# A change to a kernel

A Trainium2 kernel in raw Bass. Each change is traced through the code before it is run; then its result is given, and at the end why.

## The inputs

From the reference program:

~~~python
D_MODEL = 1024
BATCH = 1
SEQ = 512
DEPTH = 1
DEC_BATCH = 8
DEC_SEQ = 16
PAST_LEN = 1024
CHUNK = 64
GM_CHUNK = 128
GM_HEADS = 8
GM_HEAD_DIM = 128
GM_WIDTH = GM_HEADS * GM_HEAD_DIM
SSD_HEADS = 16
SSD_HEAD_DIM = 64
SSD_WIDTH = SSD_HEADS * SSD_HEAD_DIM
SSD_GROUPS = 2
SSD_STATE = 128
CONV_W = 4
CONV_DIM = SSD_WIDTH + 2 * SSD_GROUPS * SSD_STATE
D_MIX = GM_WIDTH + SSD_WIDTH
D_IN_PROJ = 2 * GM_WIDTH + SSD_WIDTH + CONV_DIM + SSD_HEADS
D_FF = 2816
N_MOD = 9
EPS = 1e-6
kernel_name = "hymba_gmlp_ssd_macaron_adaln_stream"
_drawn_inputs = setup_inputs
def setup_inputs(seed: int = 0) -> dict:
    key = jax.random.key(seed)
    ks = jax.random.split(key, 25)
    f32 = jnp.float32
    def nrm(k, shape, s):
        return jax.random.normal(k, shape, f32) * s
    dt0 = jnp.exp(jax.random.uniform(ks[17], (DEPTH, SSD_HEADS), f32, math.log(1e-3), math.log(1e-1)))
    return {
        "x_prompt": nrm(ks[0], (BATCH, SEQ, D_MODEL), 1.0),
        "x_sample": nrm(ks[1], (DEC_BATCH, DEC_SEQ, D_MODEL), 1.0),
        "state_ssm": nrm(ks[2], (DEPTH, DEC_BATCH, SSD_HEADS, SSD_HEAD_DIM, SSD_STATE), 0.1),
        "state_conv": nrm(ks[3], (DEPTH, DEC_BATCH, CONV_W - 1, CONV_DIM), 0.5),
        "c_prompt": nrm(ks[4], (BATCH, D_MODEL), 1.0),
        "c_sample": nrm(ks[5], (DEC_BATCH, D_MODEL), 1.0),
        "w_ada": nrm(ks[6], (DEPTH, D_MODEL, N_MOD * D_MODEL), 0.5 * D_MODEL ** -0.5),
        "b_ada": nrm(ks[7], (DEPTH, N_MOD * D_MODEL), 0.02),
        "norm_g": 1.0 + nrm(ks[8], (DEPTH, 3, D_MODEL), 0.02),
        "ffn_w1": nrm(ks[9], (DEPTH, 2, D_MODEL, 2 * D_FF), D_MODEL ** -0.5),
        "ffn_w2": nrm(ks[10], (DEPTH, 2, D_FF, D_MODEL), D_FF ** -0.5),
        "w_in": nrm(ks[11], (DEPTH, D_MODEL, D_IN_PROJ), D_MODEL ** -0.5),
        "gm_norm_g": 1.0 + nrm(ks[12], (DEPTH, GM_WIDTH), 0.02),
        "gm_ws": nrm(ks[13], (DEPTH, GM_HEADS, GM_CHUNK, GM_CHUNK), GM_CHUNK ** -0.5),
        "gm_b": 1.0 + nrm(ks[14], (DEPTH, GM_HEADS, GM_CHUNK), 0.02),
        "conv_w": nrm(ks[15], (DEPTH, CONV_W, CONV_DIM), CONV_W ** -0.5),
        "conv_b": nrm(ks[16], (DEPTH, CONV_DIM), 0.02),
        "dt_bias": dt0 + jnp.log(-jnp.expm1(-dt0)),
        "a_log": jnp.log(jax.random.uniform(ks[18], (DEPTH, SSD_HEADS), f32, 1.0, 16.0)),
        "d_skip": 1.0 + nrm(ks[19], (DEPTH, SSD_HEADS), 0.1),
        "ssd_norm_g": 1.0 + nrm(ks[20], (DEPTH, SSD_WIDTH), 0.02),
        "w_out": nrm(ks[21], (DEPTH, D_MIX, D_MODEL), D_MIX ** -0.5),
        "final_norm_g": 1.0 + nrm(ks[22], (D_MODEL,), 0.02),
        "w_ada_final": nrm(ks[23], (D_MODEL, 2 * D_MODEL), 0.5 * D_MODEL ** -0.5),
        "b_ada_final": nrm(ks[24], (2 * D_MODEL,), 0.02),
    }
def setup_inputs(seed=0):
    import zlib
    import numpy as np
    out = dict(_drawn_inputs(seed))
    spreads = {}
    factors = {'gm_norm_g': 8.398,
     'gm_b': 46.035,
     'd_skip': 5.295,
     'ssd_norm_g': 32.939,
     'final_norm_g': 2.875,
     'b_ada_final': 2.833}
    for name, (base, spread) in spreads.items():
        noise = np.random.default_rng([zlib.crc32(name.encode()), seed]).standard_normal(out[name].shape)
        drawn = base * np.exp(spread * noise) if base else spread * noise
        out[name] = __import__('jax').numpy.asarray(drawn.astype(out[name].dtype))
    for name, factor in factors.items():
        out[name] = (out[name] * factor).astype(out[name].dtype)
    return out
~~~

## The kernel

This version passes the check below. Parts that the changes do not touch are left out, as marked.

~~~python
from contextlib import ExitStack
import concourse.bass as bass
from concourse import mybir
F32 = mybir.dt.float32
F32R = mybir.dt.float32r
ACT = mybir.ActivationFunctionType
ALU = mybir.AluOpType
AX = mybir.AxisListType
P = 128
D_MODEL = 1024
SEQ = 512
DEC_BATCH = 8
# ... lines 13 to 15 left out
BANK = 512
TT = TOK // P
ST = TT - 1
KD = D_MODEL // P
NSTR = 1 + DEC_BATCH
# ... lines 21 to 34 left out
XT_ = D_MODEL // P
# ... lines 36 to 40 left out
EPS = 1e-6
# ... lines 42 to 46 left out
TAIL = NSTR * (CONV_W - 1)
R_NORM, R_FINAL, R_SSDN, R_CW, R_CB = 0, 24, 32, 40, 40 + CONV_W * CT
N_PAR = R_CB + CT
MIX_AT = 4
H0_RING = 4
# ... lines 52 to 57 stand in the diff
CH_DOWN = (CH_PAIR[0] + PARTS[0], CH_PAIR[1] + PARTS[1])
CH_LAST = ADA_MAIN - CH_PAIR[2]
def trunk_program(nc, x_prompt, x_sample, state_ssm, state_conv, c_prompt, c_sample, w_ada, b_ada, norm_g,
# ... lines 61 to 64 left out
    def sb(name, shape, dt=F32, stack=None):
        return (stack or top).enter_context(nc.sbuf_tensor(name, shape, dt))
    def ps(name, cols):
        return top.enter_context(nc.psum_tensor(name, [P, cols], F32))
    def sem(name):
        return top.enter_context(nc.semaphore(name))
# ... lines 71 to 76 left out
    modc = sb("modc", [P, MODT, NSTR])
    gate = sb("gate", [P, 3, KD * GRP])
    par = sb("par", [P, N_PAR])
    ident = sb("ident", [P, P])
# ... lines 81 to 83 left out
    after = sb("after", [P, 2, P])
# ... lines 85 to 88 left out
    tmp = [sb(f"tmp{i}", [P, TOK]) for i in range(2)]
    tms = [sb(f"tms{i}", [P, P]) for i in range(2)]
# ... lines 91 to 106 stand in the diff
    p_row = sb("p_row", [N_PAR, P], stack=reg)
    x_row = [sb(f"x_row{i}", [P, D_MODEL], stack=reg) for i in range(TT)]
    reg.close()
    reg = ExitStack()
    hid_hi = sb("hid_hi", [P, KD * TOK], F32R, reg)
    hid_lo = sb("hid_lo", [P, KD * TOK], F32R, reg)
# ... lines 113 to 121 stand in the diff
    sub = ExitStack()
    bcf = sb("bcf", [P, 4, TOK], stack=sub)
# ... lines 124 to 158 left out
    reg.close()
    reg = ExitStack()
    y_row = sb("y_row", [P, TT, D_MODEL], stack=reg)
    y_fm = [sb(f"y_fm{i}", [P, TOK], stack=reg) for i in range(2)]
    reg.close()
    acc = [ps("acc0", 2 * BANK), ps("acc1", 2 * BANK)]
    pB = ps("pB", 2 * BANK)
    pC = ps("pC", 2 * BANK)
    setup_in = sem("setup_in")
    vecs_in = sem("vecs_in")
    x_in = [sem(f"x_in{i}") for i in range(TT)]
# ... lines 170 to 182 stand in the diff
    w_in_sb = [sem(f"w_in_sb{i}") for i in range(2)]
    whi_done, wlo_done = sem("whi_done"), sem("wlo_done")
# ... lines 185 to 228 left out
    def kxn(w, k, n):
        return w[:, 0:k * n].rearrange("p (k n) -> p k n", n=n)
    def mod40(q, f):
        g = gate[:, q, bass.ds(f * GRP, GRP)]
        return g.rearrange("p (h g) -> p h g", h=2).unsqueeze(3).broadcast_to([P, 2, GRP // 2, DEC_SEQ])
    def by_group(ap3):
# ... lines 235 to 241 stand in the diff
    hout = [rT[:, 0:BANK], ssum[:, 0:BANK]]
    bblk = btm[:, 0:ST, :].rearrange("p c n -> p (c n)")
# ... lines 244 to 259 left out
    U_Z = U_X + CT
# ... lines 261 to 266 left out
    def unit_tiles(n, i=0):
        n += 2 * i if isinstance(i, int) else 0
# ... lines 269 to 281 left out
    class Steps:
        def __init__(self, eng, s):
            self.eng, self.s, self.n, self.i, self.start, self.per = eng, s, 0, None, 0, 0
        def done(self, ins):
            ins.then_inc(self.s, 1)
            self.n += 1
            v = self.n if self.i is None else self.i * self.per + (self.n - self.start * self.per)
# ... lines 289 to 302 left out
    def after_first(i):
        return not isinstance(i, int) or i > 0
# ... lines 305 to 313 left out
    def wait(eng, s, v):
        if not isinstance(v, int) or v > 0:
            eng.wait_ge(s, v)
    block = top.enter_context(nc.Block())
    @block.sync
    def _(sp):
        def first_col(col):
            return col if isinstance(col, int) else sp.snap(col)
        def load_unit(n, i, rows, col):
            col = first_col(col)
            wait(sp, wlo_done, n - 1 + i * 2)
            k = unit_tiles(n, i)
# ... lines 326 to 332 stand in the diff
                n, h0 = part_unit(u0, part), PART0[part]
                def pair(i, n=n, h0=h0, part=part, chunk=None, src=wada, m0=0):
                    if not isinstance(i, int) or n + i > U_F0:
                        load_unit(n, i, w1[a], i * P + h0 * P)
                        load_unit(n + 1, i, w1[a], i * P + (D_FF + h0 * P))
                    if chunk is not None:
                        load_chunk(i, chunk, src, m0)
# ... lines 340 to 345 left out
                elif part == 0:
                    have = kh
                    repeat(sp, None, 0, 0, kh, lambda i: pair(i, chunk=ADA_MAIN, src=wadaf, m0=ADA_MAIN))
# ... lines 349 to 357 left out
        def load_two(n, src, col):
            def two(i):
                for d in range(2):
                    load_unit(n + d, i, src, i * (2 * P) + (col + d * P))
            return two
        def load_first(m):
            sp.dma_start(kxn(ada_raw[m % ADA_RING], KD, ADA_COLS),
                         wada[:, :, m * ADA_COLS:(m + 1) * ADA_COLS]).then_inc(ada_in[m % ADA_RING], 16)
        sp.dma_start(c_row[0:1, :], c_prompt).then_inc(setup_in, 16)
        sp.dma_start(c_row[1:NSTR, :], c_sample).then_inc(setup_in, 16)
        sp.dma_start(b_row[0:N_MOD * KD, :], b_ada[0].rearrange("(r c) -> r c", c=P)).then_inc(setup_in, 16)
        sp.dma_start(b_row[N_MOD * KD:MODT, :], b_ada_final.rearrange("(r c) -> r c", c=P)).then_inc(setup_in, 16)
        for r, src in ((R_NORM, norm_g[0].rearrange("a (r c) -> (a r) c", c=P)),
# ... lines 371 to 374 left out
            sp.dma_start(p_row[r:r + src.shape[0], :], src).then_inc(setup_in, 16)
        for q, src in enumerate((dt_bias, a_log, d_skip)):
            sp.dma_start(vecs[:, q, :], src[0].partition_broadcast(P)).then_inc(vecs_in, 16)
        for c in range(TT):
            src = x_prompt[0, c * P:(c + 1) * P, :] if c < ST else x_sample.rearrange("b t d -> (b t) d")
            sp.dma_start(x_row[c][:, :], src).then_inc(x_in[c], 16)
# ... lines 381 to 390 stand in the diff
        sp.wait_ge(ch_tr, ADA_FIRST)
        sp.wait_ge(xt_tr, TT)
# ... lines 393 to 432 left out
    def _(pool):
# ... lines 434 to 437 left out
        st.done(nc.gpsimd.memset(ident[:, :], 0.0))
        st.done(nc.gpsimd.affine_select(out=ident[:, :], in_=ident[:, :], pattern=[[-1, P]],
                                        compare_op=ALU.not_equal, fill=1.0, base=0, channel_multiplier=1))
# ... lines 441 to 447 stand in the diff
        select(upto[:, :, :], [[0, 2], [1, P]], -1, 0)
        select(after[:, :, :], [[0, 2], [-1, P]], 1, -1)
        for t in (upto, after):
            v = t[:, 1, :].rearrange("p (b t) -> p b t", t=DEC_SEQ)
            select(v, [[-DEC_SEQ, DEC_BATCH], [0, DEC_SEQ]], 1, 0)
# ... lines 453 to 460 stand in the diff
            for f in range(KD):
                t = tms[f % 2]
# ... lines 463 to 467 left out
                for op, q in ((ALU.mult, scale), (ALU.add, shift)):
                    v = modc[:, q + f, 1:NSTR].unsqueeze(2).broadcast_to([P, DEC_BATCH, DEC_SEQ])
# ... lines 470 to 497 left out
    def _(pe):
        mm = nc.tensor.matmul
        def unit(n, i, hi, lo, k_ready, ks=None):
            p, kt = n % 2, unit_tiles(n, i)
            wh, wl = kxn(whi[p], kt, P), kxn(wlo[p], kt, P)
            ks = range(kt) if ks is None else ks
            if ks[0] == 0:
                pe.wait_ge(wlo_done, i * 2 + (n + 1))
                wait(pe, acc_free[p], i + n // 2)
            for k in ks:
                k_ready(k)
                for t, (w, a) in enumerate(((wh, hi), (wh, lo), (wl, hi))):
                    for h in range(2):
                        last = mm(acc[p][:, h * BANK:h * BANK + HALF], w[:, k, :],
# ... lines 512 to 521 left out
        def mean_square(m):
            pe.wait_ge(sq_added, (m + 1) * KD)
            out = acc[0] if m == 0 else pC
            for c in range(TT):
                last = mm(out[:, c:c + 1], ssum[:, c * P:(c + 1) * P], ones_mean[:, 0:1], start=True, stop=True)
            last.then_inc(rms_mm, 1)
        def spread_r(m):
            pe.wait_ge(diag_ready, m + 1)
            for h in range(2):
                last = mm(pC[:, h * BANK:h * BANK + HALF], ones[:, :], sq[:, h * HALF:(h + 1) * HALF],
                          start=True, stop=True)
            last.then_inc(r_mm, 1)
        def to_tokens(out, src, used, v):
            wait(pe, used, v)
            for c in range(TT):
                last = nc.tensor.transpose(out[:, c * P:(c + 1) * P], src[:, c * P:(c + 1) * P], ident[:, :])
            return last
        pe.wait_ge(masks_done, 1)
        pe.wait_ge(c_silu, 1)
        for k in range(KD):
            last = mm(pB[:, k * NSTR:(k + 1) * NSTR], c_sil[0:NSTR, k * P:(k + 1) * P], ident[0:NSTR, 0:NSTR],
                      start=True, stop=True)
        last.then_inc(c_tr, 1)
        mm(pB[:, BANK:BANK + MODT], b_row[0:MODT, :], ident[0:MODT, 0:MODT], start=True, stop=True)
        mm(pB[:, BANK + P:BANK + P + N_PAR], p_row[0:N_PAR, :], ident[0:N_PAR, 0:N_PAR],
           start=True, stop=True).then_inc(par_tr, 1)
        for c in range(TT):
            pe.wait_ge(x_in[c], 16)
            wait(pe, xt_done, c - 1)
            for f in range(KD):
# ... lines 552 to 583 stand in the diff
            if m < ADA_FIRST:
                wait(pe, ch_row, m - 1)
                first_rows(m)
            if m:
                wait(pe, ch_sum, m - 2)
                chunk_cols(0, m - 1, (m - 1) % 2, ada_row[(m - 1) % 2])
        def ffn(u0, m, t0):
            first_one = u0 == U_F0
            for part, kh in enumerate(PARTS):
                n = part_unit(u0, part)
                def pair(i, n=n, chunk=None):
                    first_pair = not after_first(i) and n == u0
                    if first_pair:
                        two_units(n, hn_wait(m))
# ... lines 598 to 604 stand in the diff
                        pe.wait_ge(ch_sum, i + chunk)
                        chunk_cols(i, chunk, 0, srow)
# ... lines 607 to 613 left out
                        pe.wait_ge(hid_ready, have + (kh if k else kh - 1))
                def down(i, n=n + 2 * kh, part=part):
# ... lines 616 to 622 stand in the diff
                        chunk_cols(i, chunk, 0, srow)
                repeat(pe, None, 0, 0, KD // 2, down)
# ... lines 625 to 630 left out
        for j in range(CT):
            last = mm(pB[:, j * 24:(j + 1) * 24], st_row[0:24, j * P:(j + 1) * P], ident[0:24, 0:24],
# ... lines 633 to 635 left out
        def conv_tr_tile(p, i, j, src=None):
            pe.wait_ge(xcv_ready, i * 2 + (j + 1))
            to_tokens(pB, tmp[p] if src is None else src, conv_tr_used, i * 2 + j).then_inc(conv_tr, 1)
# ... lines 639 to 646 left out
        for c in range(TT):
            last = mm(pC[:, c * 32:(c + 1) * 32], sq[96:P, c * P:(c + 1) * P], ident[96:P, 96:P],
# ... lines 649 to 661 left out
        for j in range(CT):
            dst = (acc[(U_Z + 1) % 2][0:TAIL, j * P:(j + 1) * P] if j < 8 else pC[0:TAIL, (j - 8) * P:(j - 7) * P])
            last = mm(dst, tails[:, j, :], ident[:, :], start=True, stop=True)
# ... lines 665 to 667 left out
        for s in range(TT * SSD_G):
            c, g = divmod(s, SSD_G)
            tok = slice(c * P, (c + 1) * P)
            dst = pB[:, s * P:(s + 1) * P] if c < ST else pC[:, BANK + g * P:BANK + (g + 1) * P]
            last = mm(dst, bcf[:, g, tok], bcf[:, SSD_G + g, tok], start=True, stop=True)
# ... lines 673 to 677 left out
        for q, mask in enumerate((upto, after)):
            mm(pC[:, q * nh:q * nh + np_], mask[:, 0, :], dt_a[:, 0:np_], start=True, stop=True)
            mm(pC[:, q * nh + np_:(q + 1) * nh], mask[:, 1, :], dt_a[:, np_:nh], start=True, stop=True)
        mm(pC[:, 2 * nh:3 * nh], ones[:, :], dt_a[:, :], start=True, stop=True)
        for j in range(HP):
            last = mm(pC[:, 3 * nh + j * DEC_BATCH:3 * nh + (j + 1) * DEC_BATCH],
# ... lines 684 to 686 left out
        def seg(s):
            pe.wait_ge(wd_ready, s + 2)
            wait(pe, gexp_done, s)
            for q in range(2):
                last = mm(pB[:, q * BANK:(q + 1) * BANK], after[:, int(s >= ST * SSD_G), :],
                          wd[:, 4 * q:4 * q + 4, :].rearrange("p a b -> p (a b)"), start=True, stop=True)
            last.then_inc(seg_done, 1)
        def within(s):
            pe.wait_ge(g_ready, s + 1)
            wait(pe, y_done, s)
            for h in range(HG):
                last = mm(pC[:, h * HDIM:(h + 1) * HDIM], gd[:, h, :], xdt[:, h * HDIM:(h + 1) * HDIM],
# ... lines 699 to 701 left out
        for s in range(ST * SSD_G):
            c, g = divmod(s, SSD_G)
            seg(s)
            if c:
                pe.wait_ge(hst_ready, s)
                mm(pC[:, BANK:2 * BANK], bcf[:, SSD_G + g, c * P:(c + 1) * P], hst[:, g * BANK:(g + 1) * BANK],
                   start=True, stop=True).then_inc(yo_mm, 1)
            def inner(k, s=s, c=c, g=g):
                if k == KD // 2:
# ... lines 711 to 713 left out
                    else:
                        wait(pe, hst_ready, s)
                    mm(pC[:, BANK:2 * BANK], btm[:, c, g * P:(g + 1) * P], xds, start=True, stop=True
# ... lines 717 to 723 left out
        for j in range(HP):
            last = nc.tensor.transpose(pB[:, j * P:(j + 1) * P], hst[:, j * P:(j + 1) * P], ident[:, :])
        last.then_inc(hout_tr, 1)
        def state_tr(j):
            pe.wait_ge(h0_in[j % H0_RING], 16 * (j // H0_RING + 1))
            wait(pe, h0T_ready, j)
            for b in range(DEC_BATCH):
                last = nc.tensor.transpose(acc_h0[:, b * P:(b + 1) * P], h0s[j % H0_RING][:, b, :], ident[:, :])
# ... lines 732 to 737 left out
        for j in range(HP):
            g, jj = divmod(j, HP // SSD_G)
            pe.wait_ge(bblk_ready, g + 1)
            wait(pe, h1_ready, j)
            for q in range(2):
                last = mm(acc_h1[:, q * BANK:(q + 1) * BANK], xds[:, jj * P:(jj + 1) * P],
                          bblk[:, q * BANK:(q + 1) * BANK], start=True, stop=True)
# ... lines 745 to 751 left out
            for b in range(DEC_BATCH):
                last = mm(pC[:, BANK + jj * P:BANK + (jj + 1) * P], hst[:, b * P:(b + 1) * P], h0T[:, b, :],
# ... lines 754 to 759 left out
        def y_tile(k):
# ... lines 761 to 763 left out
            dst = (pB, pC)[k % 2]
            wait(pe, yz_ready, k - 1)
            for c in range(TT):
                last = nc.tensor.transpose(dst[:, c * P:(c + 1) * P], ytm3[:, c, k * P:(k + 1) * P], ident[:, :])
            last.then_inc(yt_tr, 1)
        def ws_tile(h):
# ... lines 770 to 773 left out
            for dst, src in ((pB, wst), (pC, wsb)):
                last = nc.tensor.transpose(dst[:, h * P:(h + 1) * P], src[:, h, :], ident[:, :])
            if h == 7:
                last.then_inc(ws_tr, 1)
        def mix(h):
            pe.wait_ge(vn_ready, h + 1)
            wait(pe, mix_used, h)
            for c in range(TT):
                last = mm(pC[:, c * P:(c + 1) * P], xadd[:, c * P:(c + 1) * P],
                          wmT[:, int(c == ST), bass.ds(h * P, P)], start=True, stop=True)
            last.then_inc(mix_mm, 1)
        def vu(i):
# ... lines 786 to 788 left out
            to_tokens(pB, tmp[0], vc_ready, i).then_inc(vt_tr, 1)
# ... lines 790 to 797 left out
        to_tokens(pB, tmp[0], vc_ready, 0).then_inc(vt_tr, 1)
# ... lines 799 to 829 left out
    def _(act):
        st = Steps(act, act_step)
        A = nc.scalar.activation
        def hi(n, i=0):
            if isinstance(i, int) and n + 2 * i >= U_END:
# ... lines 835 to 837 left out
            wait(act, unit_done, i * 2 + (n - 1))
            A(whi[p][:, 0:w], wraw[p][:, 0:w], ACT.Copy).then_inc(whi_done, 1)
        def done(n, i=0):
            act.wait_ge(unit_done, i * 2 + (n + 1))
        def rms_root(m):
            act.wait_ge(rms_mm, m + 1)
            A(rcol[:, :], (acc[0] if m == 0 else pC)[:, 0:TT], ACT.Sqrt, bias=eps_t[:, 0:1]).then_inc(rms_sqrt, 1)
        def copy_r(m):
            act.wait_ge(r_mm, m + 1)
            A(split2(rT[:, :]), halves(pC), ACT.Copy).then_inc(rinv_ready, 1)
        def norm(m, hn0, shift, dst=None):
            for f in range(KD):
                b = modc[:, shift + f, 0:1]
                if dst is None:
# ... lines 852 to 854 left out
                    A(hn_hi[:, f * TOK + SEQ:(f + 1) * TOK], tms[f % 2][:, :], ACT.Copy).then_inc(nhi_ready, 1)
                else:
                    act.wait_ge(prod_ready, prod0[0] + f + 1)
                    wait(act, of_tr, f - 1)
                    A(dst[f % 2][:, 0:SEQ], tmp[f % 2][:, 0:SEQ], ACT.Identity, bias=b)
                    act.wait_ge(tms_ready, tms0[0] + f + 1)
                    A(dst[f % 2][:, SEQ:TOK], tms[f % 2][:, :], ACT.Copy).then_inc(of_ready, 1)
# ... lines 862 to 865 left out
        A(c_sil[:, :], c_row[:, :], ACT.Silu).then_inc(c_silu, 1)
        act.wait_ge(vecs_in, 48)
# ... lines 868 to 891 stand in the diff
        def first_row(m):
# ... lines 893 to 899 stand in the diff
                first_square(f)
            first_row(m - 1)
        hi(U_F0)
        rms_root(0)
# ... lines 904 to 914 stand in the diff
            chunk_row(i, m, 0, srow)
        def ffn(u0, t0, squares):
            first_one = u0 == U_F0
            for part, kh in enumerate(PARTS):
# ... lines 919 to 926 stand in the diff
                    wait(act, hid_ready, i + h0)
                    A(split2(silg[:, :]), halves(acc[n % 2]), ACT.Silu).then_inc(acc_free[n % 2], 1)
                    hi(n + 2, i)
                    if chunk is not None:
                        stream_row(i, chunk)
                    evacuated(act, n + 1, i)
                    A(tile(hid_hi, i), hidp[:, :], ACT.Copy).then_inc(hhi_ready, 1)
# ... lines 934 to 937 left out
                    repeat(act, None, 0, have, kh - 1, pair)
                pair(kh - 1, chunk=chunk if have == kh else None)
# ... lines 940 to 947 stand in the diff
                            stream_row(i, chunk)
                        if last and d and isinstance(i, int):
# ... lines 950 to 966 left out
        A(sq[96:P, :].rearrange("p (h x) -> p h x", h=2), halves(acc[U_DT % 2])[96:P], ACT.Copy
          ).then_inc(acc_free[U_DT % 2], 1)
        act.wait_ge(st_tr, 1)
        A(stT[:, :, :], pB[:, 0:CT * 24].rearrange("p (j r) -> p j r", r=24), ACT.Copy).then_inc(st_done, 1)
# ... lines 971 to 975 left out
        def xbc(n, i, j):
# ... lines 977 to 979 left out
            wait(act, conv_done, i * 2 + (j - 1))
            A(xpad[b][:, 3:3 + HALF], acc[p][:, 0:HALF], ACT.Copy)
            A(xpad[b][:, 3 + HALF:PAD_P], acc[p][:, BANK:BANK + SEQ - HALF], ACT.Copy)
            A(by_stream(xpad[b][:, PAD_P:PAD], PAD_S)[:, :, 3:PAD_S],
              by_stream(acc[p][:, BANK + SEQ - HALF:BANK + HALF]), ACT.Copy).then_inc(acc_free[p], 1)
            hi(n + 2, i)
            if isinstance(i, int) and j == DT_AT:
                softplus()
            act.wait_ge(conv_done, i * 2 + (j + 1))
            if j < XT_:
                dst = tmp[b]
                wait(act, conv_tr, i * 2 + (j - 1))
            else:
                dst = bcf[:, j - XT_, :]
            A(dst[:, 0:SEQ], cacc[:, 0:SEQ], ACT.Silu)
            A(by_stream(dst[:, SEQ:TOK]), by_stream(cacc[:, PAD_P:PAD], PAD_S)[:, :, 0:DEC_SEQ],
              ACT.Silu).then_inc(xcv_ready, 1)
        def conv_out(i, j):
            act.wait_ge(conv_tr, i * 2 + (j + 1))
            if j < XT_:
                dst = ytm3[:, :, bass.ds(i * 2 * P + j * P, P)]
            else:
                dst = btm[:, :, (j - XT_) * P:(j - XT_ + 1) * P]
            A(dst, pB[:, 0:TOK].rearrange("p (c n) -> p c n", c=TT), ACT.Copy).then_inc(conv_tr_used, 1)
# ... lines 1004 to 1017 left out
        A(tail_row[:, 0:2 * BANK], acc[(U_Z + 1) % 2][0:TAIL, :], ACT.Copy)
        A(tail_row[:, 2 * BANK:CONV_DIM], pC[0:TAIL, 0:CONV_DIM - 2 * BANK], ACT.Copy).then_inc(tail_done, 1)
        nh = TT * HEADS
        act.wait_ge(sums_mm, 1)
        A(expo[:, :, :].rearrange("p a b -> p (a b)"), pC[:, 0:3 * nh], ACT.Exp)
        A(decs[:, :, :].rearrange("p a b -> p (a b)"), pC[:, 3 * nh:3 * nh + HP * DEC_BATCH], ACT.Exp
          ).then_inc(expo_ready, 1)
        def decay(s):
            act.wait_ge(seg_done, s + 1)
            wait(act, y_mm, s)
            A(gd[:, :, :].rearrange("p a b -> p (a b)"), pB[:, :], ACT.Exp).then_inc(gexp_done, 1)
# ... lines 1029 to 1039 left out
        for q in range(2):
            A(hout[q], pB[:, q * BANK:(q + 1) * BANK], ACT.Copy).then_inc(hout_ready, 1)
        for j in range(HP):
            act.wait_ge(h0_tr, j + 1)
            wait(act, ys_mm, j)
            A(h0T[:, :, :].rearrange("p a b -> p (a b)"), acc_h0[:, :], ACT.Copy).then_inc(h0T_ready, 1)
            if j < SSD_G:
                decay(ST * SSD_G + j)
        def v_stats(h):
# ... lines 1049 to 1051 left out
            A(stat[:, 3, :], stat[:, 2, :], ACT.Sqrt, bias=eps_t[:, 0:1], scale=1.0 / P).then_inc(vstd_ready, 1)
        def gm_hi_part(h):
            act.wait_ge(gmp_ready, h + 1)
            A(tile(gm_hi, h), gmp[:, :], ACT.Copy).then_inc(gmhi_ready, 1)
        def vu(i):
            first = not after_first(i)
            hi(U_V + 1, i)
            if first:
                for j in range(KD):
                    act.wait_ge(yz_ready, j + 1)
                    wait(act, sq_added, 2 * KD + j)
# ... lines 1063 to 1067 left out
            wait(act, vt_tr, i)
# ... lines 1069 to 1087 left out
        for f in range(KD):
            act.wait_ge(yp_ready, f + 1)
            A(tile(hn_hi, f), tmp[f % 2][:, :], ACT.Copy).then_inc(yhi_ready, 1)
# ... lines 1091 to 1094 left out
        for f in range(KD):
# ... lines 1096 to 1100 left out
            wait(act, sq_added, 3 * KD + f)
# ... lines 1102 to 1112 left out
    def _(dve):
        V = nc.vector
        st = Steps(dve, dve_step)
        def lo(n, i=0):
            if isinstance(i, int) and n + 2 * i >= U_END:
# ... lines 1118 to 1120 left out
            V.tensor_tensor(out=wlo[p][:, 0:w], in0=wraw[p][:, 0:w], in1=whi[p][:, 0:w].bitcast(F32),
                            op=ALU.subtract).then_inc(wlo_done, 1)
        def done(n, i=0):
            dve.wait_ge(unit_done, i * 2 + (n + 1))
        def add_gated(n, i, f, q, count_x):
# ... lines 1126 to 1131 left out
            ins = V.tensor_tensor(out=x, in0=x, in1=xadd[:, :], op=ALU.add)
# ... lines 1133 to 1136 left out
        def add_square(k, square=sq):
            dve.wait_ge(sq_ready, k + 1)
            V.tensor_tensor(out=ssum[:, :], in0=ssum[:, :], in1=square[:, :], op=ALU.add).then_inc(sq_added, 1)
        def r_of(m):
            dve.wait_ge(rms_sqrt, m + 1)
            st.done(V.reciprocal(out=rcol[:, :], in_=rcol[:, :]))
            V.tensor_tensor(out=sq[:, :].rearrange("p (c n) -> p c n", c=TT),
                            in0=ident[:, :].unsqueeze(1).broadcast_to([P, TT, P]),
                            in1=rcol[:, :].unsqueeze(2).broadcast_to([P, TT, P]), op=ALU.mult
                            ).then_inc(diag_ready, 1)
        def norm(m, shift, scale, to_hn=True):
# ... lines 1148 to 1153 left out
            for f in range(KD):
# ... lines 1155 to 1166 left out
                V.scalar_tensor_tensor(out=hn_lo[:, a:b], in0=tmp[f % 2][:, 0:SEQ], scalar=modc[:, shift + f, 0:1],
                                       in1=hn_hi[:, a:b].bitcast(F32), op0=ALU.add, op1=ALU.subtract)
                V.tensor_tensor(out=hn_lo[:, b:c], in0=tms[f % 2][:, :], in1=hn_hi[:, b:c].bitcast(F32),
# ... lines 1170 to 1186 stand in the diff
            V.tensor_tensor(out=modc[:, bass.ds(i * 2 + 2 * m, 2), :],
# ... lines 1188 to 1196 stand in the diff
            for f in (m - 1, m):
                if f:
# ... lines 1199 to 1201 left out
        chunk_sum(0, ADA_FIRST - 2, 0)
        r_of(0)
        lo(U_F0 + 1)
        chunk_sum(0, ADA_FIRST - 1, 1)
        def norm_scale(row, scale):
            g = par[:, row:row + KD].unsqueeze(2).broadcast_to([P, KD, NSTR])
            v = modc[:, scale:scale + KD, :]
            return V.scalar_tensor_tensor(out=v, in0=v, scalar=1.0, in1=g, op0=ALU.add, op1=ALU.mult)
        def spread_gate(q, factor):
# ... lines 1211 to 1215 left out
            st.done(V.tensor_scalar(out=g[:, :, GRP - DEC_BATCH:GRP], in0=v[:, :, 1:NSTR],
                                    scalar1=factor, scalar2=None, op0=ALU.mult))
        dve.wait_ge(ch_sum, ADA_FIRST)
        norm_scale(R_NORM, KD).then_inc(mod_ready, 1)
        def ffn(u0, q, t0, sq0):
            first_one = u0 == U_F0
            for part, kh in enumerate(PARTS):
# ... lines 1223 to 1230 stand in the diff
                    done(n + 1, i)
                    evacuated(dve, n, i)
                    wait(dve, hid_ready, i + h0)
# ... lines 1234 to 1236 left out
                    V.tensor_tensor(out=tile(hid_lo, i), in0=hidp[:, :], in1=tile(hid_hi, i).bitcast(F32),
                                    op=ALU.subtract).then_inc(hid_ready, 1)
                    if chunk is not None:
# ... lines 1240 to 1250 left out
                if first_one and part == 2:
# ... lines 1252 to 1254 left out
                    for row, scale in ((R_NORM + KD, 4 * KD), (R_NORM + 2 * KD, 7 * KD)):
                        ins = norm_scale(row, scale)
                    ins.then_inc(mod_ready, 1)
                if not first_one and part == 0:
                    dve.wait_ge(ch_sum, ADA_ALL)
                    norm_scale(R_FINAL, 10 * KD).then_inc(mod_ready, 1)
# ... lines 1261 to 1268 stand in the diff
                        if last:
                            add_square(i * 2 + (sq0 + d))
                    if chunk is not None:
# ... lines 1272 to 1281 left out
        def xbc(n, i, j):
# ... lines 1283 to 1290 left out
            wait(dve, xcv_ready, i * 2 + j)
            w = [par[:, bass.ds(i * 2 + (R_CW + k * CT + j), 1)] for k in range(CONV_W)]
            st.done(V.tensor_scalar(out=cacc[:, 0:CONV_N], in0=xpad[b][:, 0:CONV_N], scalar1=w[0],
                                    scalar2=par[:, bass.ds(i * 2 + (R_CB + j), 1)], op0=ALU.mult, op1=ALU.add))
            for k in range(1, CONV_W):
                ins = V.scalar_tensor_tensor(out=cacc[:, 0:CONV_N], in0=xpad[b][:, k:k + CONV_N], scalar=w[k],
                                             in1=cacc[:, 0:CONV_N], op0=ALU.mult, op1=ALU.add)
# ... lines 1298 to 1311 left out
        for j in range(XT_, CT):
            if j == DT_AT:
                dve.wait_ge(dt_tr, 1)
                V.tensor_tensor(out=by_tile(dt_z),
                                in0=pC[:, 0:TT * 32].rearrange("p (c h) -> p c h", h=32)[:, :, 16:32],
                                in1=per_head[0], op=ALU.add).then_inc(dt_z_ready, 1)
                st.done(V.tensor_scalar(out=vecs[:, 1, :], in0=vecs[:, 1, :], scalar1=-1.0, scalar2=None,
                                        op0=ALU.mult))
            if j == DT_AT + 1:
                dve.wait_ge(dt_e_ready, 1)
                st.done(V.scalar_tensor_tensor(out=dt_v[:, :], in0=dt_z[:, :], scalar=0.0, in1=dt_e[:, :],
                                               op0=ALU.max, op1=ALU.add))
# ... lines 1324 to 1327 left out
        def parts(s):
            c, g = divmod(s, SSD_G)
            return c, g, c * HEADS + g * HG, ytm3[:, c, g * BANK:(g + 1) * BANK]
        def make_wd(s):
            c, g, h0, x = parts(s)
            wait(dve, seg_done, s)
# ... lines 1334 to 1336 left out
        def make_xdt(s):
            c, g, h0, x = parts(s)
            wait(dve, y_mm, s)
            st.done(V.tensor_tensor(out=heads(xdt), in0=heads(x), in1=wide(dt_v[:, h0:h0 + HG]), op=ALU.mult))
            V.tensor_tensor(out=heads(xds), in0=heads(xdt), in1=wide(expo[:, 1, h0:h0 + HG]), op=ALU.mult)
        def make_g(s):
            c, g, h0, x = parts(s)
# ... lines 1344 to 1346 left out
            wait(dve, y_done, s)
# ... lines 1348 to 1351 left out
        def add_before(s):
            c, g, h0, x = parts(s)
            V.tensor_tensor(out=heads(yt1), in0=heads(pC[:, BANK:2 * BANK]), in1=wide(expo[:, 0, h0:h0 + HG]),
                            op=ALU.mult).then_inc(yo_used, 1)
            dve.wait_ge(yo_used, s + 1 - SSD_G)
            st.done(V.tensor_tensor(out=yt2, in0=yt2, in1=yt1, op=ALU.add))
        def add_within(s):
            c, g, h0, x = parts(s)
            dve.wait_ge(y_mm, s + 1)
            V.tensor_tensor(out=x, in0=yt2, in1=pC[:, 0:BANK], op=ALU.add).then_inc(y_done, 1)
# ... lines 1362 to 1367 left out
        for a, b, src in ((0, n_p, pB[:, :]), (n_p, TT * SSD_G, pC[:, BANK:BANK + SSD_G * P])):
            V.tensor_tensor(out=cbm[:, a:b, :], in0=src.rearrange("p (s n) -> p s n", n=P),
# ... lines 1370 to 1372 left out
        for s in range(ST * SSD_G):
            c, g, h0, x = parts(s)
            wait(dve, st_mm, s)
# ... lines 1376 to 1384 left out
            hs = hst[:, g * BANK:(g + 1) * BANK]
# ... lines 1386 to 1390 left out
            if c:
                V.tensor_tensor(out=hs, in0=hs, in1=pC[:, BANK:2 * BANK], op=ALU.add).then_inc(hst_ready, 1)
            else:
                V.tensor_copy(hs, pC[:, BANK:2 * BANK]).then_inc(hst_ready, 1)
# ... lines 1395 to 1416 left out
        for j in range(HP):
# ... lines 1418 to 1427 left out
            V.tensor_tensor(out=h, in0=h, in1=acc_h1[:, :].rearrange("p (b n) -> p b n", n=NSTATE), op=ALU.add
# ... lines 1429 to 1444 left out
        for j in range(KD):
            dve.wait_ge(yt_tr, j + 1)
            V.tensor_tensor(out=ytm3[:, :, j * P:(j + 1) * P],
                            in0=(pB, pC)[j % 2][:, 0:TOK].rearrange("p (c n) -> p c n", c=TT),
# ... lines 1449 to 1456 left out
        for kind, src in enumerate((pB, pC)):
# ... lines 1458 to 1462 left out
        def v_norm(h, between=None):
# ... lines 1464 to 1478 left out
            wait(dve, v_out, h * 16)
            wait(dve, mix_mm, h)
# ... lines 1481 to 1513 left out
        for f in range(KD):
            wait(dve, yfm_split, f - 1)
# ... lines 1516 to 1572 left out
~~~

## The check

Each version is built for the chip and then run in the instruction-level simulator with its race detector on. The run must end, and the outputs must be finite and agree with the reference within bounds. A version can fail by a data race, a semaphore race, a deadlock, NaN or inf, wrong values, a read of memory that it has not written, or a refusal by the build. The simulator fills memory that was never written with NaN and refuses most reads of bytes that still belong to an earlier tile. The race detector takes semaphore waits and drains, with what follows from them, as order. Queue order serves between TensorE's matmuls and transposes, except in the row-tile case below; on another engine it does not order a compute instruction's write after an earlier compute instruction's read, whatever the distance. It also counts as data races, when nothing orders them, two engines on one PSUM bank and 32-partition quadrant, reads included; two matmuls from different row tiles of one tiling mode into one bank and quadrant; and two Pool instructions in which different Q7 cores both read or both write the same 16 partitions, the cores being counted from each operand's start partition. A wait on an engine's compute instruction covers its earlier compute instructions. Most reads of SBUF or PSUM bytes last written under another tensor's name are refused, padding included.

## Change 1, to the kernel above

~~~diff
--- before.py
+++ after.py
@@ -52,6 +52,7 @@
 ADA_COLS = 2 * P
 ADA_FIRST = 2 * D_MODEL // ADA_COLS
 ADA_RING = 4
+QUAD = 32
 ADA_MAIN = N_MOD * D_MODEL // ADA_COLS
 ADA_ALL = (N_MOD + 2) * D_MODEL // ADA_COLS
 CH_PAIR = (ADA_FIRST, ADA_FIRST + PARTS[0] + KD // 2, ADA_FIRST + PARTS[0] + PARTS[1] + KD)
@@ -91,16 +92,13 @@
     xadd = sb("xadd", [P, TOK])
     eps_t = sb("eps_t", [P, 1])
     rcol = sb("rcol", [P, TT])
-    c_hl = sb("c_hl", [P, KD, 2 * NSTR], F32R)
     b_col = sb("b_col", [P, MODT])
-    c_f32 = sb("c_f32", [P, KD, 2 * NSTR])
-    pairsum = sb("pairsum", [2 * NSTR, NSTR])
+    c_f32 = sb("c_f32", [P, KD, QUAD])
+    quadsum = sb("quadsum", [P, NSTR])
     vecs = sb("vecs", [P, 3, HEADS])
     reg = ExitStack()
     ada_raw = [sb(f"ada_raw{i}", [P, KD * ADA_COLS], stack=reg) for i in range(ADA_RING)]
-    ada_hi = [sb(f"ada_hi{i}", [P, KD * ADA_COLS], F32R, reg) for i in range(2)]
-    ada_lo = [sb(f"ada_lo{i}", [P, KD * ADA_COLS], F32R, reg) for i in range(2)]
-    ada_row = [sb(f"ada_row{i}", [2 * NSTR, ADA_COLS], stack=reg) for i in range(2)]
+    ada_row = [sb(f"ada_row{i}", [P, ADA_COLS], stack=reg) for i in range(2)]
     c_row = sb("c_row", [NSTR, D_MODEL], stack=reg)
     c_sil = sb("c_sil", [NSTR, D_MODEL], stack=reg)
     b_row = sb("b_row", [MODT, P], stack=reg)
@@ -113,9 +111,7 @@
     silg = sb("silg", [P, TOK], stack=reg)
     hidp = sb("hidp", [P, TOK], stack=reg)
     sraw = sb("sraw", [P, KD * ADA_COLS], stack=reg)
-    shi = sb("shi", [P, KD * ADA_COLS], F32R, reg)
-    slo = sb("slo", [P, KD * ADA_COLS], F32R, reg)
-    srow = sb("srow", [2 * NSTR, ADA_COLS], stack=reg)
+    srow = sb("srow", [P, ADA_COLS], stack=reg)
     reg.close()
     reg = ExitStack()
     ytm = sb("ytm", [P, TT * D_MODEL], stack=reg)
@@ -170,13 +166,11 @@
     masks_done = sem("masks_done")
     pool_step, act_step, dve_step = sem("pool_step"), sem("act_step"), sem("dve_step")
     c_silu = sem("c_silu")
-    c_tr, c_used, c_split = sem("c_tr"), sem("c_used"), sem("c_split")
+    c_tr, c_used, quads_done = sem("c_tr"), sem("c_used"), sem("quads_done")
     par_tr = sem("par_tr")
     xt_tr, xt_done = sem("xt_tr"), sem("xt_done")
     ada_in = [sem(f"ada_in{i}") for i in range(ADA_RING)]
     s_in = sem("s_in")
-    ada_hi_done, ada_lo_done = sem("ada_hi_done"), sem("ada_lo_done")
-    ch_hi, ch_lo = sem("ch_hi"), sem("ch_lo")
     ch_mm, ch_row, ch_tr, ch_sum = (
         sem("ch_mm"), sem("ch_row"), sem("ch_tr"), sem("ch_sum"))
     mod_ready = sem("mod_ready")
@@ -235,7 +229,7 @@
         return ap3.rearrange("p h (g t) -> p h g t", t=DEC_SEQ)
     def by_stream(ap, n=DEC_SEQ):
         return ap.rearrange("p (b t) -> p b t", t=n)
-    ch_rows = [pC[0:2 * NSTR, i * BANK:i * BANK + ADA_COLS] for i in range(2)]
+    ch_rows = [pC[:, i * BANK:i * BANK + ADA_COLS] for i in range(2)]
     ch_cols = [pB[:, i * BANK:i * BANK + 2 * NSTR] for i in range(2)]
     xdt, xds = sq[:, 0:HG * HDIM], xadd[:, 0:HG * HDIM]
     yt1, yt2 = tmp[0][:, 0:HG * HDIM], tmp[1][:, 0:HG * HDIM]
@@ -326,7 +320,7 @@
             sp.dma_start(kxn(wraw[n % 2], k, P), rows[:, :, bass.ds(col, P)]).then_inc(w_in_sb[n % 2], 16)
         def load_chunk(i, m, src, m0):
             col = first_col(i * ADA_COLS + (m - m0) * ADA_COLS)
-            wait(sp, ch_lo, i + (m - ADA_FIRST))
+            wait(sp, ch_mm, i + m)
             sp.dma_start(kxn(sraw, KD, ADA_COLS), src[:, :, bass.ds(col, ADA_COLS)]).then_inc(s_in, 16)
         def load_ffn(u0, a):
             for part, kh in enumerate(PARTS):
@@ -381,10 +375,7 @@
         for m in range(ADA_RING):
             load_first(m)
         for m in range(ADA_RING, ADA_FIRST):
-            if m % 2:
-                sp.wait_ge(ada_lo_done, (m - ADA_RING) // 2 + 1)
-            else:
-                sp.wait_ge(ch_mm, m + 1 - ADA_RING)
+            sp.wait_ge(ch_mm, m + 1 - ADA_RING)
             load_first(m)
         load_unit(U_F0, 0, w1[0], 0)
         load_unit(U_F0 + 1, 0, w1[0], D_FF)
@@ -441,7 +432,6 @@
         nc.gpsimd.memset(ones[:, :], 1.0)
         nc.gpsimd.memset(c_f32[:, :, :], 0.0)
         nc.gpsimd.memset(ones_mean[:, :], 1.0 / D_MODEL)
-        nc.gpsimd.memset(eps_t[:, :], EPS)
         nc.gpsimd.memset(upto[:, :, :], 1.0)
         nc.gpsimd.memset(after[:, :, :], 1.0)
         st.done(nc.gpsimd.memset(stream_of[:, :], 1.0))
@@ -453,8 +443,7 @@
             select(v, [[DEC_SEQ, DEC_BATCH], [0, DEC_SEQ]], -1, DEC_SEQ - 1)
         select(stream_of[:, :], [[-DEC_SEQ, DEC_BATCH]], 1, 0)
         select(stream_of[:, :], [[DEC_SEQ, DEC_BATCH]], -1, DEC_SEQ - 1)
-        nc.gpsimd.tensor_tensor(out=pairsum[:, :], in0=ident[0:2 * NSTR, 0:NSTR],
-                                in1=ident[0:2 * NSTR, NSTR:2 * NSTR], op=ALU.add).then_inc(masks_done, 1)
+        nc.gpsimd.memset(eps_t[:, :], EPS).then_inc(masks_done, 1)
         def norm_samples(m, used0, shift, scale):
             pool.wait_ge(rinv_ready, m + 1)
             pool.wait_ge(mod_ready, (1, 2, 2, 2, 3)[m])
@@ -552,32 +541,28 @@
                 last = nc.tensor.transpose(acc[c % 2][:, f * P:(f + 1) * P], x_row[c][:, f * P:(f + 1) * P],
                                            ident[:, :])
             last.then_inc(xt_tr, 1)
-        pe.wait_ge(c_split, 1)
-        def chunk_rows(i, m, bank, wh, wl):
-            pe.wait_ge(ch_lo, i + (m + 1 - ADA_FIRST))
+        pe.wait_ge(c_used, 1)
+        pe.wait_ge(quads_done, 1)
+        def cond_rows(bank, raw):
             for k in range(KD):
-                for t, w in enumerate((wh, wl)):
-                    last = mm(ch_rows[bank], c_hl[:, k, :], kxn(w, KD, ADA_COLS)[:, k, :],
-                              start=(k == 0 and t == 0), stop=(k == KD - 1 and t == 1))
+                q = k % (P // QUAD)
+                last = mm(ch_rows[bank][q * QUAD:(q + 1) * QUAD, :], c_f32[:, k, :], kxn(raw, KD, ADA_COLS)[:, k, :],
+                          start=(k < P // QUAD), stop=(k >= KD - P // QUAD))
             last.then_inc(ch_mm, 1)
+        def chunk_rows(i, m, bank):
+            pe.wait_ge(s_in, i * 16 + 16 * (m - ADA_FIRST + 1))
+            if isinstance(i, int) and m == ADA_FIRST:
+                pe.wait_ge(ch_row, m)
+            cond_rows(bank, sraw)
         def chunk_cols(i, m, bank, row):
             pe.wait_ge(ch_row, i + (m + 1))
             for f in range(2):
-                last = mm(ch_cols[bank][:, f * NSTR:(f + 1) * NSTR], row[:, f * P:(f + 1) * P], pairsum[:, :],
+                last = mm(ch_cols[bank][:, f * NSTR:(f + 1) * NSTR], row[:, f * P:(f + 1) * P], quadsum[:, :],
                           start=True, stop=True)
             last.then_inc(ch_tr, 1)
         def first_rows(m):
-            if m % 2 == 0:
-                pe.wait_ge(ada_in[m % ADA_RING], 16 * (m // ADA_RING + 1))
-                parts = [(c_f32, ada_raw[m % ADA_RING])]
-            else:
-                pe.wait_ge(ada_lo_done, m // 2 + 1)
-                parts = [(c_hl, ada_hi[m // 2 % 2]), (c_hl, ada_lo[m // 2 % 2])]
-            for k in range(KD):
-                for t, (c, w) in enumerate(parts):
-                    last = mm(ch_rows[m % 2], c[:, k, :], kxn(w, KD, ADA_COLS)[:, k, :],
-                              start=(k == 0 and t == 0), stop=(k == KD - 1 and t == len(parts) - 1))
-            last.then_inc(ch_mm, 1)
+            pe.wait_ge(ada_in[m % ADA_RING], 16 * (m // ADA_RING + 1))
+            cond_rows(m % 2, ada_raw[m % ADA_RING])
         for m in range(ADA_FIRST + 1):
             if m == ADA_FIRST:
                 mean_square(0)
@@ -598,7 +583,7 @@
                     else:
                         unit(n, i, hn_hi, hn_lo, lambda k: None)
                     if chunk is not None:
-                        chunk_rows(i, chunk, 0, shi, slo)
+                        chunk_rows(i, chunk, 0)
                     if not first_pair:
                         unit(n + 1, i, hn_hi, hn_lo, lambda k: None)
                     if chunk is not None:
@@ -616,7 +601,7 @@
                     chunk = CH_DOWN[part] if first_one and part < 2 else None
                     unit(n, i, hid_hi, hid_lo, hid_wait)
                     if chunk is not None:
-                        chunk_rows(i, chunk, 0, shi, slo)
+                        chunk_rows(i, chunk, 0)
                     unit(n + 1, i, hid_hi, hid_lo, hid_wait)
                     if chunk is not None:
                         pe.wait_ge(ch_sum, i + chunk)
@@ -868,24 +853,17 @@
         st.done(A(vecs[:, 1, :], vecs[:, 1, :], ACT.Exp))
         act.wait_ge(c_tr, 1)
         c_cols = pB[:, 0:KD * NSTR].rearrange("p (k c) -> p k c", c=NSTR)
-        A(c_f32[:, :, 0:NSTR], c_cols, ACT.Copy)
-        A(c_hl[:, :, 0:NSTR], c_cols, ACT.Copy).then_inc(c_used, 1)
+        A(c_f32[:, :, 0:NSTR], c_cols, ACT.Copy).then_inc(c_used, 1)
         def copy_x(c):
             act.wait_ge(xt_tr, c + 1)
             A(xT[:, :].rearrange("p (f t) -> p f t", t=TOK)[:, :, c * P:(c + 1) * P],
               acc[c % 2][:, :].rearrange("p (f t) -> p f t", t=P), ACT.Copy).then_inc(xt_done, 1)
-        def chunk_hi(i, m, dst, src):
-            A(dst[:, :], src[:, :], ACT.Copy).then_inc(ch_hi, 1)
         def chunk_row(i, m, bank, row):
             act.wait_ge(ch_mm, i + (m + 1))
             A(row[:, :], ch_rows[bank], ACT.Copy).then_inc(ch_row, 1)
         for c in range(TT):
             copy_x(c)
         act.wait_ge(xt_done, TT)
-        def first_hi(m):
-            act.wait_ge(ada_in[m % ADA_RING], 16 * (m // ADA_RING + 1))
-            wait(act, ch_mm, m - 3)
-            A(ada_hi[m // 2 % 2][:, :], ada_raw[m % ADA_RING][:, :], ACT.Copy).then_inc(ada_hi_done, 1)
         def first_square(f):
             wait(act, sq_added, f - 1)
             A(tmp[f % 2][:, :], tile(xT, f), ACT.Square).then_inc(sq_ready, 1)
@@ -893,7 +871,6 @@
             wait(act, ch_tr, m - 1)
             chunk_row(0, m, m % 2, ada_row[m % 2])
         for m in range(1, ADA_FIRST, 2):
-            first_hi(m)
             if m > 1:
                 first_row(m - 2)
             for f in (m - 1, m):
@@ -904,11 +881,6 @@
         hi(U_F0 + 1)
         first_row(ADA_FIRST - 1)
         copy_r(0)
-        def stream_hi(i, m):
-            act.wait_ge(s_in, i * 16 + 16 * (m - ADA_FIRST + 1))
-            if not (isinstance(i, int) and m == ADA_FIRST):
-                act.wait_ge(ch_mm, i + m)
-            chunk_hi(i, m, shi, sraw)
         def stream_row(i, m):
             if not (isinstance(i, int) and m == ADA_FIRST):
                 act.wait_ge(ch_tr, i + m)
@@ -919,8 +891,6 @@
                 n = part_unit(u0, part)
                 h0 = t0 + PART0[part]
                 def pair(i, n=n, h0=h0, chunk=None):
-                    if chunk is not None:
-                        stream_hi(i, chunk)
                     if after_first(i) or n != u0:
                         hi(n + 1, i)
                     done(n, i)
@@ -940,8 +910,6 @@
                 n += 2 * kh
                 def down(i, n=n, last=(part == 2), part=part):
                     chunk = CH_DOWN[part] if first_one and part < 2 else None
-                    if chunk is not None:
-                        stream_hi(i, chunk)
                     for d in range(2):
                         hi(n + d + 1, i)
                         if d == 0 and chunk is not None:
@@ -1170,17 +1138,13 @@
                                 op=ALU.subtract).then_inc(hn_ready, 1)
             nhi0[0] += KD
         nhi0 = [0]
-        dve.wait_ge(c_used, 1)
-        V.tensor_tensor(out=c_hl[:, :, NSTR:2 * NSTR], in0=pB[:, 0:KD * NSTR].rearrange("p (k c) -> p k c", c=NSTR),
-                        in1=c_hl[:, :, 0:NSTR].bitcast(F32), op=ALU.subtract).then_inc(c_split, 1)
+        dve.wait_ge(masks_done, 1)
+        V.tensor_reduce(out=quadsum[:, :], in_=ident[:, :].rearrange("p (q c) -> p c q", c=QUAD)[:, 0:NSTR, :],
+                        axis=AX.X, op=ALU.add).then_inc(quads_done, 1)
         dve.wait_ge(par_tr, 1)
         V.tensor_copy(b_col[:, :], pB[:, BANK:BANK + MODT])
         st.done(V.tensor_copy(par[:, :], pB[:, BANK + P:BANK + P + N_PAR]))
         st.done(V.memset(ssum[:, :], 0.0))
-        def chunk_lo(i, m, dst, raw, hi_half):
-            dve.wait_ge(ch_hi, i + (m + 1 - ADA_FIRST))
-            V.tensor_tensor(out=dst[:, :], in0=raw[:, :], in1=hi_half[:, :].bitcast(F32), op=ALU.subtract
-                            ).then_inc(ch_lo, 1)
         def chunk_sum(i, m, bank):
             dve.wait_ge(ch_tr, i + (m + 1))
             b = b_col[:, bass.ds(i * 2 + 2 * m, 2)].unsqueeze(2).broadcast_to([P, 2, NSTR])
@@ -1188,9 +1152,6 @@
                             in0=ch_cols[bank].rearrange("p (f c) -> p f c", c=NSTR), in1=b, op=ALU.add
                             ).then_inc(ch_sum, 1)
         for m in range(1, ADA_FIRST, 2):
-            dve.wait_ge(ada_hi_done, m // 2 + 1)
-            V.tensor_tensor(out=ada_lo[m // 2 % 2][:, :], in0=ada_raw[m % ADA_RING][:, :],
-                            in1=ada_hi[m // 2 % 2][:, :].bitcast(F32), op=ALU.subtract).then_inc(ada_lo_done, 1)
             if m > 1:
                 chunk_sum(0, m - 3, (m - 3) % 2)
                 chunk_sum(0, m - 2, (m - 2) % 2)
@@ -1223,8 +1184,6 @@
                 n = part_unit(u0, part)
                 h0 = t0 + PART0[part]
                 def pair(i, n=n, h0=h0, chunk=None):
-                    if chunk is not None:
-                        chunk_lo(i, chunk, slo, sraw, shi)
                     if after_first(i) or n != u0:
                         lo(n + 1, i)
                     lo(n + 2, i)
@@ -1261,8 +1220,6 @@
                 last = part == 2
                 def down(i, n=n, last=last, part=part):
                     chunk = CH_DOWN[part] if first_one and part < 2 else None
-                    if chunk is not None:
-                        chunk_lo(i, chunk, slo, sraw, shi)
                     for d in range(2):
                         lo(n + d + 1, i)
                         add_gated(n + d, i, i * 2 + d, q, last)
~~~

### Trace

1. Hunks in diff order.
- `QUAD = 32` is added.
- SBUF: `c_hl`, `pairsum`, `ada_hi/lo`, `shi` and `slo` go. `c_f32` becomes [128, 8, 32], `quadsum` is [128, 9], and `ada_row` and `srow` become [128, 256].
- Semaphores: `c_split`, `ada_hi_done`, `ada_lo_done`, `ch_hi` and `ch_lo` go; `quads_done` comes.
- `ch_rows` now spans 128 partitions of pC banks 0 and 1.
- SP: `load_chunk` waits on `ch_mm >= i+m`; `load_first` for m = 4..7 waits on `ch_mm >= m-3`.
- Pool: the memset of `eps_t` moves last and carries `masks_done`.
- PE: waits on `c_used` and `quads_done`; new `cond_rows`, `chunk_rows`, `first_rows`; `quadsum` is the moving operand of `chunk_cols`.
- ACT: one copy to `c_f32`; `first_hi` and `stream_hi` are dropped.
- DVE: `quadsum` is made by `tensor_reduce`; the `c_hl` split, the `ada_lo` subtractions and `chunk_lo` are dropped.

2. Space. Two [128, 2048] F32R pairs leave the first region and one leaves the hidden region. Rows of 1 KiB per partition were reserved on all partitions anyway. `c_f32` grows from 8·18·4 = 576 to 1024 bytes, while `c_hl` returns 576. Use shrinks.

3. Is `cond_rows` legal and right? For k=0..7, q = k%4 and the output is partitions 32q..32q+31, columns 0..255 of one bank. The stationary operand `c_f32[:, k, :]` has K=128, M=32, and the moving one has 256 fp32 columns. Start is true for k=0..3, one per quadrant, and k=4..7 add. The PSUM page clears bits per bank and written quadrant, so the four open groups do not disturb each other. K=128 uses every row group, so these are column tiles of one row tile, and queue order serves between them. Both operands are plain F32. Legal, and all 128 rows of each bank are written before `A(row[:, :], ch_rows[bank], ACT.Copy)` reads them.

4. Are columns 9..31 of `c_f32` defined? The Pool memset covers [128, 8, 32] before `masks_done`. PE waits on `masks_done` before the transposes that give `c_tr`, and ACT waits on `c_tr` before writing columns 0..8. Those zeros reach PE through both waits.

5. Values of `quadsum`. The view "p (q c) -> p c q" cut to c<9 gives [128, 9, 4]; the sum over q of ident[p, 32q+c] is 1 exactly when p%32 = c. Then `row.T @ quadsum` adds the four quadrant partials for stream c. The numbers are those wanted. DVE waits `masks_done` before reading `ident`, and PE waits `quads_done` before using the result.

6. `eps_t`: ACT's first visible reader is `rms_root(0)`, after `rms_mm`, which PE raises after its `masks_done` wait. Its ordering survives the move. The Pool memset touches no bytes of the selects before it.

7. Ring reuse. Loading m=4 into `ada_raw[0]` waits `ch_mm >= 1`, so row product 0 has finished reading. m=7 waits 4. In the stream, m=8, i=0 waits `ch_mm >= 8`, and chunk 9 waits 9. PE is now the only reader of `sraw`, and PE waits `s_in >= 16`, then 32. The pattern holds.

8. Each removed block took waits away. What did `first_rows(1)` get from `pe.wait_ge(ada_lo_done, m // 2 + 1)`? DVE raised `ada_lo_done` in its m=1 trip, after the two copies out of pB:
`V.tensor_copy(b_col[:, :], pB[:, BANK:BANK + MODT])` and the `par` copy from `pB[:, BANK + P:...]`. That wait therefore told PE that DVE had finished with pB bank 1. Which wait says so now?

9. The PE loop by hand.
- m=0: `first_rows(0)` waits `ada_in[0] >= 16`, writes pC bank 0, `ch_mm`=1. There is no column product.
- m=1: `wait(pe, ch_row, 0)` emits nothing; `ada_in[1] >= 16`; pC bank 1, `ch_mm`=2. Then `wait(pe, ch_sum, -1)` emits nothing; `chunk_cols(0, 0, 0, ...)` waits `ch_row >= 1` and writes pB bank 0. ACT's read there is covered by `c_used`.
- m=2: `ch_row >= 1`, `ada_in[2] >= 16`, pC bank 0. Then `wait(pe, ch_sum, 0)` emits nothing. `chunk_cols(0, 1, 1, ...)` waits `ch_row >= 2` and writes `ch_cols[1]` = pB columns 512..529, all partitions.
Columns 512..529 are among the bytes that the `b_col` copy reads.

10. Could `ch_row >= 2` carry a DVE completion through ACT? In its m=1 trip ACT runs `first_square(0)` and `first_square(1)`, whose `wait(act, sq_added, f - 1)` have values -1 and 0 and emit nothing, then `first_row(0)`. In m=3, `first_row(1)` comes before squares 2 and 3, with `wait(act, ch_tr, 0)` empty and `ch_mm >= 2`. Before that ACT waited on `c_tr`, `xt_tr`, `xt_done` and input loads. No DVE semaphore is in that chain.

11. Could another PE wait cover it? `quads_done` is raised by the reduction that stands before `dve.wait_ge(par_tr, 1)`, so it covers neither copy. `xt_done` is ACT's, `ada_in` is SP's, and SP's loads for m=0..3 are unconditional on DVE. The first `ch_sum` wait with a positive value is at m=3, after the write in question. The matmul into bank 1 is thus unordered against DVE's reads of it. It is both a write-after-read overlap and two engines in one PSUM bank and quadrants, which the PSUM page says must be semaphore-guarded.

12. Remaining places. At m=3 `ch_sum >= 1` protects bank 0. At m=8, i=0, the added `pe.wait_ge(ch_row, m)` protects pC bank 0 from ACT's earlier row read; later chunks take this from `chunk_cols`. Every `ch_mm`, `ch_row`, `ch_tr` count stays one per chunk.

13. Weighing. Operands, values, counts and coverage of memory hold. The missing link is the order between DVE's two reads of pB bank 1 after `par_tr` and PE's `chunk_cols(0, 1, 1)`, formerly supplied by `ada_lo_done`. The printed lines give no substitute, and a detector that counts only waits and drains, with what follows from them, as order between engines should report it on any schedule, even though DVE will usually be early. The forecast is a data race on pB bank 1.

Verdict before the run: it fails with a data race (chance of passing: 6 in 100).

### Result

The version failed with a data race.

~~~text
PsumBankConflict: PSUM bank conflict (core 0): PE WRITE(pB) and the earlier DVE READ(pB) both use PSUM bank 5, partitions 0-31, and nothing orders them: the earlier instruction is DVE instruction #3 and engine PE is only synchronized with DVE instructions through #1.
Prior Instruction I-6651 : DVE TensorCopy out=[dt.float32@par_set:[[100, 128], [1, 100]]] in=[dt.float32@pB_set+640:[[1024, 128], [1, 100]]]  update:S[dve_step]++1
Current Instruction I-1048 :  PE Matmult wait:S[ch_row]>=2 out=[dt.float32@pB_set+512:[[1024, 128], [1, 9]]] in=[dt.float32@quadsum_set:[[9, 128], [1, 9]], dt.float32@ada_row1_set:[[256, 128], [1, 128]]] start_tensor_calc=True stop_tensor_calc=True tile_size=(128, 128) tile_position=(0, 0) 
~~~

## Trying a fix

Step 11 found it: I-6651, DVE #3, is the `par` copy at pB+640; I-1048 is `chunk_cols(0, 1, 1)` at pB+512, after `ch_row>=2`. "Through #1" is the `quadsum` reduction. Raising `quads_done` behind both copies, #2 included, supplies the order without another semaphore.

~~~diff
--- before.py
+++ after.py
@@ -1139,10 +1139,10 @@
             nhi0[0] += KD
         nhi0 = [0]
+        dve.wait_ge(par_tr, 1)
+        V.tensor_copy(b_col[:, :], pB[:, BANK:BANK + MODT])
+        st.done(V.tensor_copy(par[:, :], pB[:, BANK + P:BANK + P + N_PAR]))
         dve.wait_ge(masks_done, 1)
         V.tensor_reduce(out=quadsum[:, :], in_=ident[:, :].rearrange("p (q c) -> p c q", c=QUAD)[:, 0:NSTR, :],
                         axis=AX.X, op=ALU.add).then_inc(quads_done, 1)
-        dve.wait_ge(par_tr, 1)
-        V.tensor_copy(b_col[:, :], pB[:, BANK:BANK + MODT])
-        st.done(V.tensor_copy(par[:, :], pB[:, BANK + P:BANK + P + N_PAR]))
         st.done(V.memset(ssum[:, :], 0.0))
         def chunk_sum(i, m, bank):
~~~

PE already waits `quads_done >= 1` before its row and column products, and the wait now covers both DVE reads of pB bank 1. PE raises `par_tr` before reaching that wait, so no cycle forms and every count stays. The remaining risk is a second race that the first hid: smaller regions move `x_row`, `sraw` and `srow` onto other aliases, and left-out lines use some of them. A pass is likely. Chance of passing: 83 in 100.

The patched version passed the check.

The run confirms the forecast: the race is gone and no second fault showed in the simulator; the patched version was not run on a chip. The patch cures the fault and keeps the whole change. It gives up the early reduction, which can no longer run before `par_tr`, and PE's row products now wait for both copies although only `chunk_cols(0, 1, 1, ...)` needs them. The kept `masks_done` wait is implied by `par_tr`.

## Why change 1 failed

The deciding rule is that two engines may not use one PSUM bank and quadrant without an order between them, reads included. It stands in the check's description and in the Trainium skill's page "PSUM — Partial Sum Buffer".

In the passing kernel the same copies and the same write stood, but `first_rows(1)` waited for `ada_lo_done` >= 1, raised by a DVE subtraction after both copies.

A chip run was not made. The page reports an error and wrong read data on overlap, and the write also overlaps bytes of the `b_col` copy, so harm is possible wherever timing lets PE catch up.

The trace in hindsight. The forecast before the first run was right, and for the reported cause. Steps 8 to 11 decided it. Steps 8 and 13 name both copies, and step 9 the bytes of `b_col` that the write overlaps; the message names the later `par` copy, in the same bank.

Step 12 is off in "the added `pe.wait_ge(ch_row, m)` protects pC bank 0": `chunk_cols(0, 7, ...)`, issued earlier by PE, already waited for `ch_row` >= 8, so the added wait protects nothing new.

The patched version passed, which settles for the simulator the doubts on quadrant groups, `quadsum`, ring reuse and `eps_t`. Steps 10 and 11 could not search the left-out lines of ACT and PE for a further wait; the message shows that none gave PE an order behind either copy.

To carry over. When a change deletes a producer stage, list each wait that went with it and ask which other accesses of the engine that raised its semaphore it ordered, here PSUM copies from a bank that the waiting engine writes next. A wait on a new semaphore that a compute instruction raises covers that engine's compute instructions only up to the one that raises it, with what those had waited for.
